# A change to a kernel

A Trainium2 kernel in raw Bass. Each change is traced through the code before it is run; then its result is given, and at the end why.

## The inputs

From the reference program:

~~~python
D_MODEL = 1024
BATCH = 1
SEQ = 512
DEPTH = 2
DEC_BATCH = 1
DEC_SEQ = 256
PAST_LEN = 128
N_META = 16
RMS_EPS = 1e-6
NEG = -1e30
M_HEADS = 4
M_DK = 128
M_DV = 256
M_CHUNK = 64
M_PAD = M_CHUNK - N_META
M_QK_W = M_HEADS * M_DK
M_V_W = M_HEADS * M_DV
M_IN_W = 2 * M_QK_W + 2 * M_V_W + 4 * M_HEADS
D_HEADS = 8
D_HD = 64
D_QK_W = D_HEADS * 2 * D_HD
D_V_W = D_HEADS * 2 * D_HD
D_IN_W = 2 * D_QK_W + D_V_W
ROPE_THETA = 500000.0
ROPE_DIM = D_HD // 4
Q_BLOCK = 128
FF = -(-8 * D_MODEL // (3 * 256)) * 256
N_M_LAYERS = (DEPTH + 1) // 2
N_D_LAYERS = DEPTH // 2
kernel_name = "hybrid_bidir_mlstm_diffattn_encoder"
_drawn_inputs = setup_inputs
def setup_inputs(seed: int = 0) -> dict:
    key = jax.random.key(seed)
    ks = jax.random.split(key, 24)
    f32 = jnp.float32
    def nrm(k, shape, scale):
        return jax.random.normal(k, shape, f32) * scale
    fg_off = jnp.concatenate([jnp.zeros((M_HEADS,), f32), jnp.linspace(3.0, 6.0, M_HEADS, dtype=f32),
                              jnp.zeros((M_HEADS,), f32), jnp.linspace(3.0, 6.0, M_HEADS, dtype=f32)])
    return {
        "x_prompt": nrm(ks[0], (BATCH, SEQ, D_MODEL), 1.0),
        "x_sample": nrm(ks[1], (DEC_BATCH, DEC_SEQ, D_MODEL), 1.0),
        "meta_tokens": nrm(ks[2], (N_META, D_MODEL), 1.0),
        "norm_mix": 1.0 + nrm(ks[3], (DEPTH, D_MODEL), 0.05),
        "norm_ffn": 1.0 + nrm(ks[4], (DEPTH, D_MODEL), 0.05),
        "m_w_in": nrm(ks[5], (N_M_LAYERS, D_MODEL, M_IN_W), D_MODEL ** -0.5),
        "m_b_gate": fg_off[None, :] + nrm(ks[6], (N_M_LAYERS, 4 * M_HEADS), 0.1),
        "m_g_head": 1.0 + nrm(ks[7], (N_M_LAYERS, M_DV), 0.05),
        "m_w_out": nrm(ks[8], (N_M_LAYERS, M_V_W, D_MODEL), M_V_W ** -0.5),
        "d_w_in": nrm(ks[9], (N_D_LAYERS, D_MODEL, D_IN_W), D_MODEL ** -0.5),
        "d_g_q": 1.0 + nrm(ks[10], (N_D_LAYERS, D_HD), 0.05),
        "d_g_k": 1.0 + nrm(ks[11], (N_D_LAYERS, D_HD), 0.05),
        "d_lam_q1": nrm(ks[12], (N_D_LAYERS, D_HD), 0.1),
        "d_lam_k1": nrm(ks[13], (N_D_LAYERS, D_HD), 0.1),
        "d_lam_q2": nrm(ks[14], (N_D_LAYERS, D_HD), 0.1),
        "d_lam_k2": nrm(ks[15], (N_D_LAYERS, D_HD), 0.1),
        "d_g_sub": 1.0 + nrm(ks[16], (N_D_LAYERS, 2 * D_HD), 0.05),
        "d_w_out": nrm(ks[17], (N_D_LAYERS, D_V_W, D_MODEL), D_V_W ** -0.5),
        "ffn_w_in": nrm(ks[18], (DEPTH, D_MODEL, 2 * FF), D_MODEL ** -0.5),
        "ffn_w_out": nrm(ks[19], (DEPTH, FF, D_MODEL), FF ** -0.5),
    }
def setup_inputs(seed=0):
    import zlib
    import numpy as np
    out = dict(_drawn_inputs(seed))
    spreads = {}
    factors = {'d_lam_q2': 200.0, 'd_lam_q1': 2.996}
    for name, (base, spread) in spreads.items():
        noise = np.random.default_rng([zlib.crc32(name.encode()), seed]).standard_normal(out[name].shape)
        drawn = base * np.exp(spread * noise) if base else spread * noise
        out[name] = __import__('jax').numpy.asarray(drawn.astype(out[name].dtype))
    for name, factor in factors.items():
        out[name] = (out[name] * factor).astype(out[name].dtype)
    return out
~~~

## The kernel

This version passes the check below. Parts that the changes do not touch are left out, as marked.

~~~python
import math
from contextlib import ExitStack
import concourse.bass as bass
from concourse import mybir
F32 = mybir.dt.float32
F32R = mybir.dt.float32r
ALU = mybir.AluOpType
ACT = mybir.ActivationFunctionType
AX = mybir.AxisListType
P = 128
D = 1024
KT = D // P
META = 16
LENS = (META + 512, META + 256)
T = sum(LENS)
HT = T // 2
KP = KT // 2
SEGS = ((0, LENS[0] - META, META), (LENS[0] - META, T - 2 * META, LENS[0] + META))
TQ = T - 2 * META
# ... lines 20 to 23 left out
M_HEADS, M_DK, M_DV = 4, 128, 256
D_HEADS, D_HD = 8, 64
EPS = 1e-6
FAR = 1e30
LAMBDA_INIT = 0.8 - 0.6 * math.exp(-0.3)
ROPE_THETA, ROPE_DIM = 500000.0, D_HD // 4
TILES = [(s, t0, min(P, LENS[s] - a)) for s in (0, 1) for a in range(0, LENS[s], P)
# ... lines 31 to 36 stand in the diff
MIX0 = 0
OUT0 = MIX0 + 6 * M_HEADS
MIX1 = OUT0 + KT
OUT1 = MIX1 + 3 * D_HEADS
# ... lines 41 to 47 left out
YL_AT = {OUT0: 2 * M_HEADS, MIX1: 2 * M_HEADS, OUT1: 2 * M_HEADS + D_HEADS, FFN1: 2 * M_HEADS + D_HEADS}
# ... lines 49 to 147 left out
        self.eng, self.sem, self.base, self.n = eng, sem, 0, 0
# ... lines 149 to 160 left out
def trunk(nc, x_prompt, x_sample, meta_tokens, norm_mix, norm_ffn, m_w_in, m_b_gate, m_g_head, m_w_out,
# ... lines 162 to 164 left out
    with ctx:
        def sb(name, shape, dt=F32, where=None):
            return (where or ctx).enter_context(nc.sbuf_tensor(name, shape, dt))
        def sem(name):
            return ctx.enter_context(nc.semaphore(name))
# ... lines 170 to 182 left out
        ss = sb("ss", [P, NT])
        rs = sb("rs", [P, NT])
        epsc = small[:, 0:1]
        def place(at, *tensors):
            with ExitStack() as stack:
                if at:
                    sb(f"below_{tensors[0][0]}", [P, at // 4], F32, stack)
                return [sb(name, shape, dt, stack) for name, shape, dt in tensors]
# ... lines 191 to 193 left out
        SPLIT_X = 4 * 2 * KT * T
        xh, xl = place(0, ("xh", [P, KT, T], F32R), ("xl", [P, KT, T], F32R))
        yh, yl = place(Y_AT, ("yh", [P, KT, T], F32R), ("yl", [P, KT, T], F32R))
        spare, = place(Y_AT, ("spare", [P, 2, KT, T], F32))
        wk, = place(WK_AT, ("wk", [P, 9, T], F32))
        low_rows, = place(WK_AT, ("low_rows", [P, 2, T], F32R))
        wkf = wk[:, :, :].rearrange("p a b -> p (a b)")
        graw, gwh, gwl, prow = place(SPLIT_X, ("graw", [P, KT, 16], F32), ("gwh", [P, KT, P], F32R),
                                     ("gwl", [P, KT, P], F32R), ("prow", [NPAR, P], F32))
        vh, wt, ce, dd, rd, maskb = place(SPLIT_X, ("vh", [P, NT, M_DV + 2], F32R), ("wt", [P, 5, LENS[0] + P], F32),
                                   ("ce", [P, NT, 4], F32), ("dd", [P, 2, 2], F32), ("rd", [P, 2, 2], F32),
                                          ("maskb", [P, P], F32))
        wtl, = place(SPLIT_X + 4 * NT * (M_DV + 2), ("wtl", [P, 5, LENS[0] + P], F32R))
        vl_parts = [y[:, KT - 2:KT, :].rearrange("p a b -> p (a b)")[:, 0:len(tiles) * (M_DV + 2)]
                    .rearrange("p (i c) -> p i c", i=len(tiles)) for y, tiles in zip((yh, yl), OF_SEQ)]
        h_kept = nc.dram_tensor("h_kept", (P, KP, T), F32, kind="Internal").ap()
        h_first_kept = nc.dram_tensor("h_first_kept", (P, 2, T), F32, kind="Internal").ap()
        mrow, = place(WK_AT + 9 * ROW, ("mrow", [P, T], F32))
# ... lines 212 to 217 stand in the diff
            ("rsum", [P, NQ, 2], F32), ("ratio", [P, NQ], F32), ("lv", [P, 4, D_HD], F32), ("lam", [P, 8], F32),
            ("gsub", [P, 1], F32), ("gswap", [P, 2], F32), ("kd", [P, 2, 2 * META], F32))
        sx = [place(0, (f"sx{layer}", [P, KP * NPROD, 2, WIDTH[layer]], F32R))[0] for layer in range(2)]
        FX_AT = tuple(4 * 2 * NPROD * KP * w for w in WIDTH)
        fx = [place(FX_AT[layer], *((f"fx{layer}{odd}", [P, NPROD, 2, WIDTH[layer]], F32R) for odd in range(2)))
              for layer in range(2)]
        GU_AT = tuple(at + 4 * 2 * 2 * NPROD * w for at, w in zip(FX_AT, WIDTH))
        gt = [place(GU_AT[layer], *((f"gt{layer}{odd}", [P, 2 * WIDTH[layer]], F32) for odd in range(2))) for layer in range(2)]
        ut = [place(GU_AT[layer] + 4 * 4 * WIDTH[layer], *((f"ut{layer}{odd}", [P, 2 * WIDTH[layer]], F32) for odd in range(2)))
              for layer in range(2)]
        first_gate_up = [place(FX_AT[layer] + 4 * 2 * NPROD * WIDTH[layer], (f"gt_first{layer}", [P, 2 * WIDTH[layer]], F32),
                               (f"ut_first{layer}", [P, 2 * WIDTH[layer]], F32)) for layer in range(2)]
        w5h, w5l, raws = place(WK_AT + 7 * ROW + 192, ("w5h", [P, KP * P], F32R), ("w5l", [P, KP * P], F32R),
# ... lines 231 to 235 left out
        results, = place(0, ("results", [P, KT, TQ], F32))
        tsum, tsq, xe, xo, tx1, tx2 = zip(*(place(
            WK_AT, (f"tsum{layer}", [P, 2 * w], F32), (f"tsq{layer}", [P, 2 * w], F32), (f"xe{layer}", [P, 2 * w], F32),
            (f"xo{layer}", [P, 2 * w], F32), (f"tx1{layer}", [P, w], F32), (f"tx2{layer}", [P, w], F32))
            for layer, w in enumerate(WIDTH)))
        xe_other, sq_late = place(WK_AT + 4 * 5 * TQ, ("xe_other", [P, TQ], F32), ("sq_late", [P, TQ], F32))
        wrh, wrl = place(WK_AT + 9 * ROW - 2 * 4 * KT * P, ("wrh", [P, KT * P], F32R), ("wrl", [P, KT * P], F32R))
        ps = ctx.enter_context(nc.psum_tensor("ps", [P, 8, 512], F32))
        def pair(p, rows=P):
            return ps[0:rows, 2 * p:2 * p + 2, 0:HT]
        def flat(p):
            return ps[:, 2 * p:8 if p == 2 else 2 * p + 2, :].rearrange("p a b -> p (a b)")
# ... lines 248 to 310 left out
        def prob(i, c):
            at_col = PROBS + (2 * (i % 2) + c) * LENS[0]
            return wkf[:, at_col:at_col + LENS[0]]
        acc_o = ps[:, 5, P:2 * P]
        TAIL = LENS[0] - 512
        def scores_of(i):
            keys = LENS[Q_SEQ[i]]
            if keys <= 512:
                return ps[:, 1:3, 0:keys]
            base = 1024 - TAIL
            return ps[:, 0:4, :].rearrange("p a b -> p (a b)")[:, 0:2 * base].rearrange("p (c k) -> p c k", c=2)[:, :, 0:keys]
        square_sums = ps[:, 0, 2 * P:2 * P + 2 * (NQ + NT)]
        turn_bank = ps[:, 3, :]
# ... lines 324 to 353 left out
        out_read, hidden_ready = sem("out_read"), sem("hidden_ready")
        pair_summed, pair_high, pair_low = sem("pair_summed"), sem("pair_high"), sem("pair_low")
        sums_copied = [sem("sums_copied0"), sem("sums_copied1")]
# ... lines 357 to 362 stand in the diff
        xf_ready, tx_ready, sxh_ready, sxl_ready = sem("xf_ready"), sem("tx_ready"), sem("sxh_ready"), sem("sxl_ready")
        qsq_ready, qks_done, qk_root = sem("qsq_ready"), sem("qks_done"), sem("qk_root")
        lt_ready, lt_turned, kn_ready = sem("lt_ready"), sem("lt_turned"), sem("kn_ready")
        va_turned, va_ready = sem("va_turned"), sem("va_ready")
        sc_ready, nb_ready, probs_ready, a_ready = sem("sc_ready"), sem("nb_ready"), sem("probs_ready"), sem("a_ready")
        a_turned, at_ready, o_done, o_ready, osq_ready, oroot = (sem(n) for n in ("a_turned", "at_ready", "o_done", "o_ready", "osq_ready", "oroot"))
# ... lines 369 to 407 left out
        def _(sp):
            def weights(n, slot, src, k=KT):
                sp.wait_ge(w_split, n - 1)
                sp.dma_start(raw[:, slot, 0:k * P].rearrange("p (k c) -> p k c", k=k),
                             src).then_inc(raw_in[slot], 16)
# ... lines 413 to 459 left out
            for r in range(XT):
                src = x_prompt[0, r * P:(r + 1) * P, :] if r < 4 else x_sample[0, (r - 4) * P:(r - 3) * P, :]
                sp.dma_start(wkf[:, r * D:(r + 1) * D], src).then_inc(x_in[r], 16)
                if r == 0:
                    sp.dma_start(wkf[0:META, XT * D:(XT + 1) * D], meta_tokens).then_inc(meta_in, 16)
# ... lines 465 to 487 left out
            sp.wait_ge(s_ready, M_HEADS * NT)
            sp.wait_ge(h_first_stored, 16)
            sp.dma_start(h[:, 0:2, :], h_first_kept).then_inc(h_first_back, 16)
            sp.wait_ge(pv_done, M_HEADS * NT)
# ... lines 492 to 520 left out
        def _(pool):
# ... lines 522 to 531 left out
            for k in range(KT):
                pool.tensor_tensor(spread[1][:, k], source[:, k], spread[0][:, k].bitcast(F32),
                                   ALU.subtract).then_inc(gate_split, 1)
# ... lines 535 to 567 left out
            def low_parts(layer):
                for n, (s, j) in enumerate(ORDER):
                    pool.wait_ge(prod_hi, NF * layer + n + 1)
                    columns = k_tiles_of(s) * P
                    for c in pieces(columns):
                        ins = pool.tensor_tensor(slot_of(n, 1)[:, c], raw_of(n)[:, c], slot_of(n, 0)[:, c].bitcast(F32),
                                                 ALU.subtract)
# ... lines 575 to 585 left out
            def split_rest(q):
                n, part = REST1 + q, slice(q * 4 * P, (q + 1) * 4 * P)
                high, low = wrh[:, part], wrl[:, part]
                pool.wait_ge(o_turned, 2 * D_HEADS)
                pool.wait_ge(raw_in[q], 16 * (n // 2 + 1))
                for c in pieces(4 * P):
                    ins = pool.tensor_copy(high[:, c], raw[:, q, c])
                ins.then_inc(w_hi, 1)
                pool.wait_ge(w_hi, n + 1)
                for c in pieces(4 * P):
                    ins = pool.tensor_tensor(low[:, c], raw[:, q, c], high[:, c].bitcast(F32), ALU.subtract)
                ins.then_inc(w_split, 1)
            pool.wait_ge(prod_done, NF - 3)
            pool.wait_ge(w_hi, MIX1 + 1)
# ... lines 600 to 607 stand in the diff
                split(n, n % 2, n // 2 + 1)
                if n - MIX1 - 2 < 4 * N_PART - 2:
                    add_for_sum(1, n - MIX1 - 2)
# ... lines 611 to 623 left out
        def _(pe):
            def run_block(n, slot, p, xs=(xh, xl), k_tiles=KT, between={}, tokens="all", free=True, k0=0, k1=None,
# ... lines 626 to 630 left out
                parts = {"all": [(ps[:, 2 * p + half, 0:HT], half * HT, (half + 1) * HT) for half in range(2)],
                         "shared": [(flat(p)[:, a:b], META + a, META + b) for a, b in ((0, 512), (512, T - META))],
                         "inner": [(flat(p)[:, a:b], t, t + b - a) for a, b, t in SEGS],
                         "packed": [(flat(p)[:, a:b], a, b) for a, b, t in SEGS],
                         "first half": [(ps[:, 2 * p, 0:HT], 0, HT)],
                         "second half": [(ps[:, 2 * p + 1, 0:HT], HT, T)]}[tokens]
                for k in range(k0, k1 or k_tiles):
                    small = list(weave.get(k, ()))
                    for q, (w, x) in enumerate(((wh, xs[0]), (wh, xs[1]), (wl, xs[0]))):
                        for out, a, b in parts:
                            mm = pe.matmul(out, w[:, slot, k * P:(k + 1) * P], x[:, k, a:b], start=(k + q == 0),
                                           stop=(k == k_tiles - 1 and q == 2), skip_group_check=True)
# ... lines 643 to 649 left out
            def sum_squares(count):
                pe.wait_ge(sq_summed, KT * count)
                src = {1: wk[:, 6, :], 2: tsum[0][:, :], 3: wk[:, 3, :]}[count]
                parts = [(ps[:, 6 + half, 0:HT], half * HT, (half + 1) * HT) for half in range(2)]
# ... lines 654 to 659 left out
            def add_squares(src, first=False, last=False):
                for a, b, t in SEGS:
                    mm = pe.matmul(flat(3)[:, a:b], ones[:, :], src[:, a:b], start=first, stop=last,
                                   skip_group_check=True)
# ... lines 664 to 692 left out
            def product(layer, s, j, k0=0, k1=None):
# ... lines 694 to 708 left out
                for k in range(k0, k1 or tiles):
# ... lines 710 to 716 left out
                    for q, (low_w, low_x) in enumerate(((0, 0), (0, 1), (1, 0))):
                        x = (sx[layer][:, k * NPROD + j, low_x, :] if s in TILE_OF else
                             pair_factor(layer, OUT_PAIRS[OUT_OF[s][0]][0] + k, j, low_x))
                        mm = pe.matmul(product_bank(layer, s, j), slot_of(n, low_w)[:, k * P:(k + 1) * P], x,
                                       start=(j in OPENS and k + q == 0), stop=(k == tiles - 1 and q == 2),
                                       skip_group_check=True)
# ... lines 723 to 778 left out
            pe.transpose(ps[:, 5, 0:NPAR], prow[:, :], ident[0:NPAR, 0:NPAR]).then_inc(par_turned, 1)
# ... lines 780 to 801 left out
            def mlstm_head(hd, n, first=False, last=False):
# ... lines 803 to 824 left out
                def scores(j):
# ... lines 826 to 835 left out
                    for t, (k, q) in enumerate(((high_rows, high_rows), (high_rows, low_rows), (low_rows, high_rows))):
                        for a in range(0, LENS[s], columns):
                            mm = pe.matmul(flat(2)[0:tz, base + a:base + a + columns], k[:, 1, t0:t0 + tz],
                                           q[:, 0, START[s] + a:START[s] + a + columns], start=(t == 0), stop=(t == 2),
                                           skip_group_check=True)
                    mm.then_inc(s_ready, 1)
                def read_state(i):
# ... lines 843 to 848 left out
                    for d in range(2):
                        js = [j for j in tiles if (j <= i if d == 0 else j >= i)]
                        for j in js:
# ... lines 852 to 854 left out
                            high, low = weights_high(q, off + tz)[:, off:off + tz], wtl[:, q, off:off + tz]
                            for t, (w, v) in enumerate(((high, vh[:, j, :]), (high, vl(j)), (low, vh[:, j, :]))):
                                mm = pe.matmul(ps[0:tz, 4 + 2 * (i % 2) + d, 0:M_DV + 2], w, v,
                                               start=(j == js[0] and t == 0), stop=(j == js[-1] and t == 2),
                                               skip_group_check=True)
# ... lines 860 to 902 left out
            def square_sum(i):
                if i < NQ:
                    lhs = q_sq[:, i * P:(i + 1) * P]
                elif i < NQ + NT - 1:
                    t0 = TILES[i - NQ][1]
                    lhs = k_sq[:, t0:t0 + P]
                else:
                    lhs = k_sq[:, T - META:T]
                mm = pe.matmul(square_sums[0:lhs.shape[1], 2 * i:2 * i + 2], lhs, cst[:, COMP:COMP + 2],
                               start=True, stop=True, skip_group_check=True)
                if i == NQ - 1:
                    mm.then_inc(qks_done, 1)
            def key_sums(g, k, done=None):
# ... lines 916 to 919 left out
                keys = [lambda i=i: square_sum(i) for i in range(NQ, NQ + NT)]
# ... lines 921 to 924 left out
            def turn_key_roots(g, part):
# ... lines 926 to 930 left out
                for i in ((0, 1, 2, 3), (5, 6, 4, 7))[part]:
                    _, t0, tz = TILES[i]
                    mm = pe.transpose(turn_bank[:, t0 - base:t0 - base + tz], key_roots[0:tz, i * P:(i + 1) * P],
                                      ident[0:tz, 0:tz])
                mm.then_inc(lt_turned, 1)
            def turn_values(hd, n, part):
# ... lines 937 to 943 stand in the diff
                mm.then_inc(va_turned, 1)
            def turn_output(hd, odd, part):
# ... lines 946 to 950 left out
                for i in range(a, b):
                    mm = pe.transpose(turn_bank[:, (i - a) * P:(i - a + 1) * P], on(odd, i), ident)
                mm.then_inc(o_turned, 1)
            def attn_scores(hd, odd, i, first=False):
                s = Q_SEQ[i]
                keys = LENS[s]
# ... lines 957 to 961 left out
                def component(c, a, b):
                    rows = slice(D_HD * c, D_HD * (c + 1))
                    return pe.matmul(both[:, c, a:b], wk[rows, odd, i * P:(i + 1) * P],
                                     wk[rows, 2 + odd, START[s] + a:START[s] + b], start=True, stop=True)
                if keys > 512:
                    between = ps[:, 1, :].rearrange("p (c k) -> p c k", c=512 // TAIL)[:, 0:512 // TAIL:512 // TAIL - 1, :]
                    pe.matmul(between, wk[:, odd, i * P:(i + 1) * P], kd[:, odd, :], start=True, stop=True,
                              skip_group_check=True)
# ... lines 970 to 975 left out
            def turn_attention(hd, i, first):
# ... lines 977 to 979 left out
                for q, j in enumerate(OF_SEQ[Q_SEQ[i]]):
                    sz = TILES[j][2]
                    dst = ps[:, 4, q * P:(q + 1) * P] if sz == P else ps[0:sz, 5, 0:P]
                    mm = pe.transpose(dst, prob(i, 0)[:, q * P:q * P + sz], ident)
# ... lines 984 to 996 stand in the diff
                    if k0 == 0:
                        pe.wait_ge(acc_free, n)
# ... lines 999 to 1089 left out
            def rest(q, t, p):
                if t == 0:
                    pe.wait_ge(w_split, REST1 + q + 1)
                for k in range(EARLY_K, KT):
                    col = (4 * q + 2 * (k - EARLY_K) + t) * P
                    for w, x, part in ((wrh, yh, 0), (wrh, yl, 1), (wrl, yh, 2)):
                        for a, b, _ in SEGS:
                            mm = pe.matmul(flat(p)[:, a:b], w[:, col:col + P], x[:, k, a:b],
                                           start=(k == EARLY_K and part == 0), stop=(k == KT - 1 and part == 2),
                                           skip_group_check=True)
                mm.then_inc((rest_done, block_done)[t], 1)
            pe.wait_ge(probs_ready, D_HEADS * 2 * NQ)
# ... lines 1102 to 1124 left out
        def _(ve):
# ... lines 1126 to 1129 left out
            def evacuate_shared(n, p, dst):
                ve.wait_ge(block_done, n + 1)
                ve.tensor_tensor(dst[:, META:T], flat(p)[:, 0:T - META], rstd[:, META:T], ALU.mult)
                ve.tensor_tensor(dst[:, 0:META], flat(p)[:, 512:512 + META], rstd[:, 0:META], ALU.mult).then_inc(acc_free, 1)
# ... lines 1134 to 1141 left out
            def split_low(src, dst_h, dst_l, ready, done):
                ve.wait_ge(yh_ready, ready)
                ve.tensor_tensor(dst_l, src, dst_h.bitcast(F32), ALU.subtract).then_inc(done, 1)
# ... lines 1145 to 1174 left out
            def combinations(layer, at):
# ... lines 1176 to 1181 left out
                def low(j, src):
                    ve.wait_ge(sxh_ready, done + j + 1)
                    ve.tensor_tensor(sx[layer][:, k * NPROD + j, 1, :], src,
                                     sx[layer][:, k * NPROD + j, 0, :].bitcast(F32), ALU.subtract).then_inc(sxl_ready, 1)
# ... lines 1186 to 1194 left out
                ve.tensor_tensor(n1, xev[:, first], xev[:, second], ALU.subtract).then_inc(tx_ready, 1)
# ... lines 1196 to 1205 left out
                ve.scalar_tensor_tensor(n2, n1, -1.0, xod[:, second], ALU.mult, ALU.subtract).then_inc(tx_ready, 1)
                ve.tensor_tensor(xev[:, second], xod[:, second], xev[:, second], ALU.subtract).then_inc(tx_ready, 1)
# ... lines 1208 to 1215 left out
                ve.scalar_tensor_tensor(xod[:, first], n2, -1.0, xod[:, first], ALU.mult, ALU.subtract).then_inc(tx_ready, 1)
# ... lines 1217 to 1242 left out
            def low_and_squares(i):
                m, c = LAST_ORDER[i], i + KT * 2
                ve.wait_ge(xh_ready, KT + i + 1)
                ve.scalar_tensor_tensor(xl[:, m, :], h[:, m, :], par[:, MIXN + KT + m:MIXN + KT + m + 1],
                                        xh[:, m, :].bitcast(F32), ALU.mult, ALU.subtract).then_inc(xl_ready, 1)
# ... lines 1248 to 1253 left out
            def ffn(layer):
# ... lines 1255 to 1291 left out
                def even_difference(f):
                    gate, up = gate_up(layer, f)
                    ve.wait_ge(hidden_ready, hidden_done(layer, f))
                    ve.tensor_tensor(gate[:, second], up[:, first], up[:, second], ALU.subtract).then_inc(pair_summed, 1)
                def odd_differences(f):
# ... lines 1297 to 1299 left out
                    ve.scalar_tensor_tensor(pair_source(layer, b, T2), gate0[:, second], -1.0, up1[:, second],
                                            ALU.mult, ALU.subtract).then_inc(pair_summed, 1)
                    ve.tensor_tensor(gate1[:, second], up1[:, second], up0[:, second], ALU.subtract).then_inc(pair_summed, 1)
                def last_difference(f):
# ... lines 1304 to 1307 left out
                    ve.scalar_tensor_tensor(up0[:, first], pair_source(layer, b, T2), -1.0, up1[:, first],
                                            ALU.mult, ALU.subtract).then_inc(pair_summed, 1)
                def low(b, j):
                    ve.wait_ge(pair_high, pair_done(layer, b, j))
                    ve.tensor_tensor(pair_factor(layer, b, j, 1), pair_source(layer, b, j),
                                     pair_factor(layer, b, j, 0).bitcast(F32), ALU.subtract).then_inc(pair_low, 1)
                def add_out(s, j):
# ... lines 1315 to 1320 left out
                    ve.tensor_tensor(part, part, product_bank(layer, s, j),
                                     ALU.add if result_of(s, j)[0] >= 4 else ALU.subtract).then_inc(out_read, 1)
# ... lines 1323 to 1386 left out
            def fold_half(k, half):
                a, b = half * HT, (half + 1) * HT
                ve.wait_ge((half_xh, xh_ready)[half], k + 1)
                ve.scalar_tensor_tensor(xl[:, k, a:b], h[:, k, a:b], par[:, MIXN + k:MIXN + k + 1], xh[:, k, a:b].bitcast(F32),
                                        ALU.mult, ALU.subtract).then_inc((half_xl, xl_ready)[half], 1)
# ... lines 1392 to 1401 left out
            for s in range(2):
                ve.tensor_copy(h[:, :, START[s]:START[s] + META],
                               ps[:, 4, 0:KT * META].rearrange("p (k c) -> p k c", k=KT)).then_inc(h_ready, 1)
            ve.wait_ge(par_turned, 1)
            ve.tensor_copy(par[:, :], ps[:, 5, 0:NPAR]).then_inc(par_ready, 1)
# ... lines 1407 to 1440 left out
            for s in range(2):
# ... lines 1442 to 1445 left out
                for d in range(2):
                    src, dst = slice(32 + 64 * d, 36 + 64 * d), slice(64 * d, 64 * d + M_HEADS)
# ... lines 1448 to 1452 left out
            for s in range(2):
                for d in range(2):
                    rows = slice(64 * d, 64 * d + M_HEADS)
# ... lines 1456 to 1459 left out
            def mlstm_head(hd, n, first=False):
# ... lines 1461 to 1466 left out
                def query_key_lows():
                    for x in range(2):
                        ve.wait_ge(qk_high, hd * 2 + (x + 1))
                        ve.tensor_tensor(low_rows[:, x, :], wk[:, x, :], high_rows[:, x, :].bitcast(F32),
                                         ALU.subtract).then_inc(qk_low, 1)
# ... lines 1472 to 1499 left out
                def state_weights_low(j):
# ... lines 1501 to 1503 left out
                    rows = P if first and q == 4 else tz
                    ve.tensor_tensor(wtl[0:rows, q, 0:columns], wt[0:rows, q, 0:columns],
                                     weights_high(q, columns)[0:rows, :].bitcast(F32), ALU.subtract).then_inc(wtl_ready, 1)
                def values_low():
                    def low(a, b, rows, at_col, part):
                        ve.tensor_tensor(part[0:rows, :, 0:M_DV],
                                         flat(2)[0:rows, at_col:at_col + (b - a) * M_DV].rearrange("p (i c) -> p i c", i=b - a),
                                         vh[0:rows, a:b, 0:M_DV].bitcast(F32), ALU.subtract).then_inc(vl_ready, 1)
                    ve.wait_ge(vn_ready, hd * 3 + 1)
                    low(0, 4, P, 0, vl_parts[0][:, 0:4, :])
                    ve.wait_ge(vn_ready, hd * 3 + 3)
                    low(5, 7, P, 4 * M_DV, vl_parts[1][:, 0:2, :])
                    low(4, 5, META, 6 * M_DV, vl_parts[0][:, 4:5, :])
                    low(7, 8, META, 7 * M_DV, vl_parts[1][:, 2:3, :])
# ... lines 1518 to 1603 left out
            def invert_key_roots(g, odd):
# ... lines 1605 to 1607 left out
                ve.tensor_copy(key_roots.rearrange("p (i f) -> p i f", i=2 * NT),
                               qkr[:, odd, 2 * NQ:].unsqueeze(2).to_broadcast([P, 2 * NT, D_HD])).then_inc(lt_ready, 1)
# ... lines 1610 to 1615 left out
            def normalise_k(g, odd, x, part):
                a, b = ((0, TILES[4][1]), (TILES[4][1], T))[part]
                rows, keys, at_col = ((slice(D_HD, P), slice(0, TAIL), slice(TAIL, 2 * TAIL)),
                                      (slice(0, D_HD), slice(512, LENS[0]), slice(0, TAIL)))[part]
                ve.wait_ge(lt_turned, g * 2 + (part + 1))
                v.wait()
                v(ve.tensor_tensor(kd[rows, odd, at_col], turn_bank[rows, keys.start - a:keys.stop - a], x[rows, keys], ALU.mult))
                v.wait()
                ve.tensor_tensor(x[:, a:b], turn_bank[:, 0:b - a], x[:, a:b], ALU.mult)\
# ... lines 1625 to 1631 left out
            def combine(hd, i):
                keys = LENS[Q_SEQ[i]]
                ve.wait_ge(probs_ready, hd * (2 * NQ) + (2 * i + 2))
                v(ve.reciprocal(rsum[:, i, :], sums[:, i, :]))
                v.wait()
                v(ve.scalar_tensor_tensor(ratio[:, i:i + 1], sums[:, i, 0:1], lam[:, 7:8], rsum[:, i, 1:2],
                                          ALU.mult, ALU.mult))
# ... lines 1639 to 1644 stand in the diff
            def scale_output(hd, odd):
                ve.wait_ge(oroot, hd + 1)
                v(ve.reciprocal(rs[:, 0:NQ], rs[:, 0:NQ]))
# ... lines 1648 to 1652 left out
            def deliver(hd, part):
# ... lines 1654 to 1658 left out
                ve.scalar_tensor_tensor(tile_of(yl, hd)[:, a:b], turn_bank[:, 0:b - a], gsub[:, 0:1],
                                        tile_of(yh, hd)[:, a:b].bitcast(F32), ALU.mult, ALU.subtract)\
                  .then_inc((ol_ready, yl_ready)[part], 1)
# ... lines 1662 to 1687 stand in the diff
                    evacuate_inner(n + 1, 3, qx, False)
                maxima(hd, odd, 4)
                output(hd, odd, 2)
                if not last:
# ... lines 1692 to 1697 stand in the diff
                maxima(hd, odd, 5)
                if not last:
                    normalise_k(hd + 1, even, kx, 0)
                output(hd, odd, 3)
                if not last:
                    invert_query_roots(hd + 1, even)
# ... lines 1704 to 1709 stand in the diff
                    maxima(hd + 1, even, 0)
                if not first:
# ... lines 1712 to 1736 left out
            with ve.Fori(0, (D_HEADS - 2) // 2) as it:
                v.loop_start(it, A_PER)
                for sub in range(2):
# ... lines 1740 to 1745 stand in the diff
                deliver(D_HEADS - 1, part)
            for k in range(KP):
# ... lines 1748 to 1750 left out
        def _(sc):
            def high(src, dst, ready, done=yh_ready):
                sc.wait_ge(yt_ready, ready)
                sc.sem_inc(scalar_passed, 1)
                sc.activation(dst, src, ACT.Copy).then_inc(done, 1)
            def root(count):
                sc.wait_ge(norm_sum, count)
                dst, src = (two(rstd[:, :]), pair(3)) if count < 4 else (rstd[:, 0:TQ], packed_acc(3))
                sc.activation(dst, src, ACT.Sqrt, bias=epsc, scale=1.0 / D).then_inc(norm_root, 1)
            def high_part(layer, n):
# ... lines 1761 to 1771 left out
                sc.activation(slot_of(n, 0)[:, 0:columns], raw_of(n)[:, 0:columns], ACT.Copy).then_inc(prod_hi, 1)
            def product_copy(layer, f, j):
# ... lines 1774 to 1784 left out
                sc.activation(dst, product_bank(layer, s, j), ACT.Copy).then_inc(copy_ready, 1)
            def high_of_pair(layer, b, j):
# ... lines 1787 to 1798 left out
                sc.activation(pair_factor(layer, b, j, 0), pair_source(layer, b, j), ACT.Copy).then_inc(pair_high, 1)
            def combinations(layer, at):
# ... lines 1801 to 1816 left out
                def with_gain(m, dst):
# ... lines 1818 to 1826 left out
                    sc.activation(dst[:, :], h[:, m, 0:2 * w], ACT.Copy, scale=gain).then_inc(xf_ready, 1)
                def high(j, src):
                    sc.activation(sx[layer][:, k * NPROD + j, 0, :], src, ACT.Copy).then_inc(sxh_ready, 1)
# ... lines 1830 to 1887 left out
            def lambda_loads():
                sc.wait_ge(prod_split, NF - 3)
                for q, src in enumerate((d_lam_q1, d_lam_k1, d_lam_q2, d_lam_k2)):
                    sc.dma_start(lv[:, q, :], src.to_broadcast([P, D_HD])).then_inc(lam_in, 16)
# ... lines 1892 to 1898 left out
            def copy_result(t):
# ... lines 1900 to 1902 left out
                sc.activation(results[:, m, half_of(1, half)], ps[:, bank, 0:WIDTH[1]], ACT.Copy).then_inc(out_copied, 1)
# ... lines 1904 to 1963 left out
            for at_row, src in ((MIXN, norm_mix.rearrange("l (k p) -> (l k) p", p=P)),
                                (FFNN, norm_ffn.rearrange("l (k p) -> (l k) p", p=P)),
                                (GHEAD, m_g_head[0].rearrange("(k p) -> k p", p=P)), (GSUB, d_g_sub)):
                sc.dma_start(prow[at_row:at_row + src.shape[0], :], src).then_inc(params_in, 16)
            for at_row, src in ((GQ, d_g_q), (GK, d_g_k)):
                for c in range(2):
                    sc.dma_start(prow[at_row:at_row + 1, c * D_HD:(c + 1) * D_HD], src).then_inc(params_in, 16)
# ... lines 1971 to 1976 left out
            def keep_x(r, tiles):
                sc.wait_ge(x_turned, r + 1)
                t0 = META + r * P if r < 4 else LENS[0] + META + (r - 4) * P
                sc.activation(h[:, tiles, t0:t0 + P],
                              flat(X_PAIR[r % 2]).rearrange("p (k c) -> p k c", k=KT)[:, tiles, :],
                              ACT.Copy).then_inc(x_kept_odd, 1)
# ... lines 1983 to 2016 left out
            def query_key_high(n, x):
                sc.wait_ge(acc_free, n + (x + 1))
                sc.activation(high_rows[:, x, :], wk[:, x, :], ACT.Copy).then_inc(qk_high, 1)
# ... lines 2020 to 2026 left out
            def mlstm_head(hd, n, first=False):
# ... lines 2028 to 2030 left out
                for d in range(2):
                    sc.activation(two(wk[:, 2 + d, :]), pair(2 + d), ACT.Copy).then_inc(mrep_ready, 1)
                if not first:
                    query_key_high(n, 1)
                def values():
                    sc.wait_ge(v_turned, hd + 1)
                    sc.activation(vh[:, 0:4, 0:M_DV], flat(2)[:, 0:4 * M_DV].rearrange("p (i c) -> p i c", i=4),
                                  ACT.Copy).then_inc(vn_ready, 1)
                    sc.activation(vh[:, 5:7, 0:M_DV], flat(2)[:, 4 * M_DV:6 * M_DV].rearrange("p (i c) -> p i c", i=2),
                                  ACT.Copy).then_inc(vn_ready, 1)
                    sc.activation(vh[0:META, 4:8:3, 0:M_DV],
                                  flat(2)[0:META, 6 * M_DV:8 * M_DV].rearrange("p (i c) -> p i c", i=2),
                                  ACT.Copy).then_inc(vn_ready, 1)
                def decays(j):
# ... lines 2045 to 2048 left out
                    rows = wt[0:tz, q, :]
# ... lines 2050 to 2058 left out
                def state_weights_high(j):
# ... lines 2060 to 2062 left out
                    rows = P if first and q == 4 else tz
                    sc.activation(weights_high(q, columns)[0:rows, :], wt[0:rows, q, 0:columns], ACT.Copy).then_inc(wth_ready, 1)
# ... lines 2065 to 2072 left out
                for j in OF_SEQ[0]:
# ... lines 2074 to 2078 left out
                for j in OF_SEQ[0]:
                    state_weights_high(j)
                for i in OF_SEQ[0]:
                    squares(i)
                for j in OF_SEQ[1]:
                    decays(j)
                for j in OF_SEQ[1]:
                    state_weights_high(j)
                for i in OF_SEQ[1]:
# ... lines 2088 to 2093 left out
                for c in range(2):
                    high(wk[:, c, :], yh[:, bass.ds(hd * 2 + c, 1), :].rearrange("p a b -> p (a b)"), hd * 2 + (c + 1))
# ... lines 2096 to 2104 left out
            def key_query_roots(g):
                sc.wait_ge(qks_done, g + 1)
                end = 2 * (NQ + NT - 1)
                for rows, a, b in ((P, 0, end), (META, end, end + 2)):
                    ins = sc.activation(qk2[0:rows, a:b], square_sums[0:rows, a:b], ACT.Sqrt,
                                        bias=epsc[0:rows, :], scale=1.0 / D_HD)
# ... lines 2111 to 2114 left out
            def values(g, odd, part):
                sc.wait_ge(va_turned, g * 2 + (part + 1))
                src = turn_bank.rearrange("p (i c) -> p i c", i=4)
                if part == 0:
# ... lines 2119 to 2125 stand in the diff
                    sc.wait_ge(nb_ready, hd * NQ + (i + 1))
                    sc.activation(prob(i, c)[:, 0:keys], scores_of(i)[:, c, :], ACT.Exp, bias=nb[:, i, c:c + 1],
                                  scale=qkr[:, odd, 2 * i + c:2 * i + c + 1], accum_out=sums[:, i, c:c + 1]).then_inc(probs_ready, 1)
# ... lines 2129 to 2136 stand in the diff
                    sc.wait_ge(osq_ready, hd * NQ + i)
                sc.activation(junk, on(odd, i), ACT.Square, accum_out=oss[:, odd, i:i + 1]).then_inc(osq_ready, 1)
            def deliver(hd, part):
# ... lines 2140 to 2142 left out
                sc.activation(tile_of(yh, hd)[:, a:b], turn_bank[:, 0:b - a], ACT.Copy, scale=gsub[:, 0:1])\
# ... lines 2144 to 2187 left out
            sc.wait_ge(attn_zeroed, 2)
# ... lines 2189 to 2223 left out
~~~

## The check

Each version is built for the chip and then run in the instruction-level simulator with its race detector on. The run must end, and the outputs must be finite and agree with the reference within bounds. A version can fail by a data race, a semaphore race, a deadlock, NaN or inf, wrong values, a read of memory that it has not written, or a refusal by the build. The simulator fills memory that was never written with NaN and refuses most reads of bytes that still belong to an earlier tile. The race detector takes semaphore waits and drains, with what follows from them, as order. Queue order serves between TensorE's matmuls and transposes, except in the row-tile case below; on another engine it does not order a compute instruction's write after an earlier compute instruction's read, whatever the distance. It also counts as data races, when nothing orders them, two engines on one PSUM bank and 32-partition quadrant, reads included; two matmuls from different row tiles of one tiling mode into one bank and quadrant; and two Pool instructions in which different Q7 cores both read or both write the same 16 partitions, the cores being counted from each operand's start partition. A wait on an engine's compute instruction covers its earlier compute instructions. Most reads of SBUF or PSUM bytes last written under another tensor's name are refused, padding included.

## Change 1, to the kernel above

~~~diff
--- before.py
+++ after.py
@@ -31,6 +31,8 @@
          for t0 in (sum(LENS[:s]) + a,)]
 START = (0, LENS[0])
 OF_SEQ = ([0, 1, 2, 3, 4], [5, 6, 7])
+SHORT = (4, 7)
+HIGH_AGAIN, LOW_ROWS = slice(32, 32 + META), slice(64, 64 + META)
 NT = len(TILES)
 NQ = TQ // P
 Q_SEQ = (0, 0, 0, 0, 1, 1)
@@ -212,6 +214,7 @@
         cq, ck, sq, sk, va, at = place(
             SPLIT_X, ("cq", [P, LENS[0]], F32), ("ck", [P, LENS[0]], F32), ("sq", [P, LENS[0]], F32),
             ("sk", [P, LENS[0]], F32), ("va", [P, 2, NT, P], F32), ("at", [P, 2, 5, P], F32))
+        va_r, at_r = place(SPLIT_X + 4 * 4 * LENS[0], ("va_r", [P, 2, NT, P], F32R), ("at_r", [P, 2, 5, P], F32R))
         qk2, qkr, oss, mx, nb, sums, rsum, ratio, lv, lam, gsub, gswap, kd = place(
             WK_AT + 9 * ROW, ("qk2", [P, 2 * (NQ + NT)], F32), ("qkr", [P, 2, 2 * (NQ + NT)], F32),
             ("oss", [P, 2, NQ], F32), ("mx", [P, NQ, 2], F32), ("nb", [P, NQ, 2], F32), ("sums", [P, NQ, 2], F32),
@@ -357,6 +360,7 @@
         sums_added = [sem("sums_added0"), sem("sums_added1")]
         sums_second = [sem("sums_second0"), sem("sums_second1")]
         sums_fourth = [sem("sums_fourth0"), sem("sums_fourth1")]
+        va_low, at_short, at_low = sem("va_low"), sem("at_short"), sem("at_low")
         maskb_in, attn_zeroed = sem("maskb_in"), sem("attn_zeroed")
         squares_taken = sem("squares_taken")
         copy_ready, sum_ready, um_ready, g_ready = sem("copy_ready"), sem("sum_ready"), sem("um_ready"), sem("g_ready")
@@ -600,8 +604,8 @@
             for c in pieces(KT * P):
                 ins = pool.tensor_tensor(wl[:, 0, c], raw[:, 0, c], wh[:, 0, c].bitcast(F32), ALU.subtract)
             ins.then_inc(w_split, 1)
-            for x in (at[:, :, :, :], va[:, :, :, :]):
-                pool.memset(x, 0.0).then_inc(attn_zeroed, 1)
+            for x in (at_r[:, :, 4, :], va_r[:, :, 4:8:3, :]):
+                pool.memset(x.bitcast(F32), 0.0).then_inc(attn_zeroed, 1)
             pool.wait_ge(prod_done, NF)
             split(MIX1 + 1, 1, MIX1 // 2 + 1)
             for n in range(MIX1 + 2, OUT1):
@@ -937,7 +941,7 @@
                 if part == 0:
                     pe.wait_ge(acc_free, n)
                 else:
-                    pe.wait_ge(va_ready, hd * 3 + 1)
+                    pe.wait_ge(va_ready, hd * 4 + 1)
                 for q, i in enumerate(((0, 1, 2, 3), (5, 6, 4, 7))[part]):
                     _, t0, tz = TILES[i]
                     mm = pe.transpose(turn_bank[0:tz, q * P:(q + 1) * P], v_raw[:, t0:t0 + tz], ident)
@@ -984,13 +988,16 @@
                 mm.then_inc(a_turned, 1)
             def attend(hd, odd, i):
                 pe.wait_ge(at_ready, hd * NQ + (i + 1))
+                pe.wait_ge(at_low, hd * NQ + (i + 1))
                 if i == 0:
-                    pe.wait_ge(va_ready, hd * 3 + 3)
-                js = OF_SEQ[Q_SEQ[i]]
-                for q, j in enumerate(js):
-                    mm = pe.matmul(acc_o, at[:, i % 2, q, :], va[:, odd, j, :],
-                                   start=(q == 0), stop=(j == js[-1]), skip_group_check=True)
-                mm.then_inc(o_done, 1)
+                    pe.wait_ge(va_ready, hd * 4 + 4)
+                    pe.wait_ge(va_low, hd + 1)
+                *full, short = OF_SEQ[Q_SEQ[i]]
+                for q, j in enumerate(full):
+                    pe.matmul(acc_o, at[:, i % 2, q, :], va[:, odd, j, :], start=(q == 0), stop=False,
+                              skip_group_check=True)
+                pe.matmul(acc_o, at_r[:, i % 2, 4, :], va_r[:, odd, short, :], start=False, stop=True,
+                          skip_group_check=True).then_inc(o_done, 1)
             def head(hd, odd, n, first=False, last=False):
                 even = 1 - odd
                 def keys_block(k0, k1):
@@ -1639,6 +1646,15 @@
                 v.wait()
                 ve.scalar_tensor_tensor(prob(i, 0)[:, 0:keys], prob(i, 1)[:, 0:keys], ratio[:, i:i + 1],
                                         prob(i, 0)[:, 0:keys], ALU.mult, ALU.add).then_inc(a_ready, 1)
+            def values_low(hd, odd):
+                ve.wait_ge(va_ready, hd * 4 + 4)
+                ve.tensor_tensor(va_r[HIGH_AGAIN, odd, 4:8:3, :],
+                                 turn_bank.rearrange("p (i c) -> p i c", i=4)[0:META, 2:4, :],
+                                 va_r[0:META, odd, 4:8:3, :].bitcast(F32), ALU.subtract).then_inc(va_low, 1)
+            def turned_low(hd, i):
+                ve.wait_ge(at_short, hd * NQ + (i + 1))
+                ve.tensor_tensor(at_r[LOW_ROWS, i % 2, 4, :], ps[0:META, 5, 0:P], at_r[0:META, i % 2, 4, :].bitcast(F32),
+                                 ALU.subtract).then_inc(at_low, 1)
             def output(hd, odd, i):
                 ve.wait_ge(o_done, hd * NQ + (i + 1))
                 ve.tensor_scalar(on(odd, i), acc_o, rsum[:, i, 0:1], None, ALU.mult).then_inc(o_ready, 1)
@@ -1662,26 +1678,32 @@
             def head(hd, odd, n, first=False, last=False):
                 even = 1 - odd
                 qx, kx = wk[:, even, 0:TQ], wk[:, 2 + even, :]
+                if not first:
+                    turned_low(hd - 1, NQ - 1)
                 combine(hd, 0)
                 maxima(hd, odd, 1)
                 if not first:
                     output(hd - 1, even, NQ - 1)
                 combine(hd, 1)
+                values_low(hd, odd)
                 if last:
                     add_tile(OUT1, EARLY[0], 3)
                 else:
                     evacuate(n, 3, kx)
+                turned_low(hd, 0)
                 maxima(hd, odd, 2)
                 output(hd, odd, 0)
                 if not last:
                     ve.wait_ge(acc_free, n + 1)
                     rope_start(1, kx)
+                turned_low(hd, 1)
                 combine(hd, 2)
                 maxima(hd, odd, 3)
                 output(hd, odd, 1)
                 if not last:
                     rope_end(1, kx, hd + 1)
                 combine(hd, 3)
+                turned_low(hd, 2)
                 if last:
                     add_tile(OUT1 + 1, EARLY[1], 3)
                 else:
@@ -1692,6 +1714,7 @@
                     ve.wait_ge(acc_free, n + 2)
                     rope_start(0, qx)
                     rope_end(0, qx, hd + 1)
+                turned_low(hd, 3)
                 combine(hd, 4)
                 if not last:
                     invert_key_roots(hd + 1, even)
@@ -1704,6 +1727,7 @@
                     normalise_k(hd + 1, even, kx, 1)
                 if not first:
                     scale_output(hd - 1, even)
+                turned_low(hd, 4)
                 if last:
                     add_tile(OUT1 + 2, EARLY[2], 3)
                 else:
@@ -1740,6 +1764,7 @@
                     head(it * 2 + (1 + sub), 1 - sub, it * 6 + (MIX1 + 6 + 3 * sub))
             v.loop_end((D_HEADS - 2) // 2, A_PER)
             head(D_HEADS - 1, 1, None, last=True)
+            turned_low(D_HEADS - 1, NQ - 1)
             output(D_HEADS - 1, 1, NQ - 1)
             scale_output(D_HEADS - 1, 1)
             for part in range(2):
@@ -2119,7 +2144,8 @@
                     sc.activation(va[:, odd, 0:4, :], src, ACT.Copy).then_inc(va_ready, 1)
                 else:
                     sc.activation(va[:, odd, 5:7, :], src[:, 0:2, :], ACT.Copy).then_inc(va_ready, 1)
-                    sc.activation(va[0:META, odd, 4:8:3, :], src[0:META, 2:4, :], ACT.Copy).then_inc(va_ready, 1)
+                    for rows in (slice(0, META), LOW_ROWS):
+                        sc.activation(va_r[rows, odd, 4:8:3, :], src[0:META, 2:4, :], ACT.Copy).then_inc(va_ready, 1)
             def exps(hd, odd, i):
                 keys = LENS[Q_SEQ[i]]
                 for c in range(2):
@@ -2129,8 +2155,10 @@
             def turned(hd, i):
                 sc.wait_ge(a_turned, hd * NQ + (i + 1))
                 full = len(OF_SEQ[Q_SEQ[i]]) - 1
-                sc.activation(at[:, i % 2, 0:full, :], ps[:, 4, 0:full * P].rearrange("p (q c) -> p q c", q=full), ACT.Copy)
-                sc.activation(at[0:META, i % 2, full, :], ps[0:META, 5, 0:P], ACT.Copy).then_inc(at_ready, 1)
+                sc.activation(at_r[0:META, i % 2, 4, :], ps[0:META, 5, 0:P], ACT.Copy).then_inc(at_short, 1)
+                sc.activation(at_r[HIGH_AGAIN, i % 2, 4, :], ps[0:META, 5, 0:P], ACT.Copy)
+                sc.activation(at[:, i % 2, 0:full, :], ps[:, 4, 0:full * P].rearrange("p (q c) -> p q c", q=full),
+                              ACT.Copy).then_inc(at_ready, 1)
             def squared(hd, odd, i):
                 sc.wait_ge(o_ready, hd * NQ + (i + 1))
                 if i:
~~~

### Trace

1. Hunks in order.
- `SHORT`, `HIGH_AGAIN` = partitions 32:48, `LOW_ROWS` = 64:80.
- `va_r`, `at_r`: F32R tensors placed at `SPLIT_X + 4*4*LENS[0]`.
- New semaphores `va_low`, `at_short`, `at_low`.
- Pool memsets now cover `at_r[:, :, 4, :]` and `va_r[:, :, 4:8:3, :]` only.
- PE `turn_values` part 1 waits `va_ready >= hd*4+1`.
- PE `attend` gains waits on `at_low` and `va_low`; the short tile is a matmul on `at_r`/`va_r`.
- Vector gains `values_low` (reads `turn_bank`, bank 3) and `turned_low` (reads `ps[0:META, 5, 0:P]`, bank 5).
- Five hunks place these calls in Vector's `head` and after the last head.
- ScalarE `values` part 1 copies the short tiles twice; `va_ready` rises 4 per head.
- ScalarE `turned` now does: bank 5 copy (`at_short`), second bank 5 copy, bank 4 copy (`at_ready`).

2. Placement. cq, ck, sq, sk take 4 × 528 × 4 = 8448 bytes, which equals `4*4*LENS[0]`. So `va_r` overlays `va` (8192 bytes) and `at_r` overlays `at` (5120 bytes). No space is added.

3. Names and first writes. `attend` reads `at[..., q]` for the full tiles only: q = 0..3 for sequence 0, q = 0..1 for sequence 1. `turned` writes `at[:, i%2, 0:full]` under that name. `va` tiles 0–3, 5 and 6 are written under `va`. Slot 4 of `at_r` and tiles 4, 7 of `va_r` are zeroed on all 128 partitions under their own names. Sequence 1 now uses slot 4 instead of slot 2, for both write and read. Every read has a writer under the same name.

4. Arithmetic. Rows 0:16 give at_hi·va_hi. Rows 32:48 give at_hi·va_lo, since `at_r[HIGH_AGAIN]` is the high copy and `va_r[HIGH_AGAIN]` the difference. Rows 64:80 give at_lo·va_hi. All other rows are zero. This is the three-term split in one K=128 matmul, and the values agree.

5. Legality. `turned_low` has one PSUM input and one SBUF input, so the one-PSUM-input limit holds and there are no two SBUF inputs in different quadrants. Outputs start at partitions 32 and 64, both quadrant starts. Pool memsets SBUF through an F32 view. On an F32R matmul closing a group opened by F32 matmuls, the Trainium skill does not say.

6. Counts. `va_ready`: part 0 adds 1, part 1 adds 1 + 2, total 4. Head 0 waits for 1 and 4; head 7 waits for 29 and 32. `at_short`, `at_low` and `at_ready` each rise 6 per head. `turned_low` runs for (hd,0)..(hd,4) inside head hd, and (hd,5) at the start of the next head or after the last one. That makes 48 calls, and the last waits for 7·6+6 = 48. `va_low` rises once per head. The counts match.

7. Bank 5 between ScalarE and Vector. Is the second ScalarE copy ordered against `turned_low`? The ScalarE lines are:
`sc.activation(at_r[0:META, ...], ps[0:META, 5, 0:P], ...).then_inc(at_short, 1)`
`sc.activation(at_r[HIGH_AGAIN, ...], ps[0:META, 5, 0:P], ACT.Copy)`, which has no increment.
Vector does `ve.wait_ge(at_short, hd*NQ+(i+1))` and then reads `ps[0:META, 5, 0:P]`.
That wait covers the first copy and earlier ScalarE work, not the second copy, which is issued after it. The second copy is first covered by `at_ready`, which `turned_low` does not wait on. In the other direction, `turned` waits only on `a_turned`, which comes before both reads.

8. Could an earlier Vector wait imply `at_ready` for the same tile? For hd=0, i=0, Vector's preceding work is `combine(0,0)`, `maxima(0,..,1)`, `combine(0,1)`, `values_low` and `evacuate`. `output(0,..,0)` waits `o_done >= 1`, which follows `at_ready >= 1`, but it stands after `turned_low(0,0)`. It has to, because `attend` needs `at_low`. `combine(0,1)` waits `probs_ready >= 4`; that would cover `turned(0,0)` only if ScalarE issued `exps(0,1)` after it. ScalarE's head order is left out.

9. The last call depends least on that order. `turned_low(7,5)` waits `at_short >= 48`. The final `probs_ready` value of 96 comes from `exps(7,5)`, which must precede `turned(7,5)`: `a_turned` 48 needs `combine(7,5)`, which needs those exps. Later ScalarE increments (`osq_ready` of tile 5, `oroot` of head 7) need `o_ready` 48, which follows this call. The last printed `o_done` wait before it is `output(7,..,3)` (46); tile 4 gives at most 47. Neither reaches `at_ready` 48. The same holds for `turned_low(hd-1, 5)` at the very start of each middle head. No printed line orders the pair.

10. Consequence. Both engines read bank 5, partitions 0–15, so quadrant 0. The Trainium skill, page "PSUM — Partial Sum Buffer", states that two engines on one bank and quadrant collide, a ScalarE read against a VectorE read included. The check counts this as a data race whatever the timing, since only waits give order. When Vector is already waiting on `at_short`, its read also starts just as the second copy runs.

11. `values_low` on bank 3. The wait `va_ready >= hd*4+4` covers all of ScalarE's `values` reads and the write of `va_r[0:META]`. Is PE's next use of `turn_bank` ordered after Vector's read? `attend(hd,0)` waits `va_low`, which orders the PE work that follows it. The waits of `turn_key_roots` and `turn_output` are left out, so any bank 3 write before `attend(hd,0)` cannot be decided.

12. PE against `turned_low` on bank 5. `acc_o` shares bank 5, and `attend(i)` waits `at_low` i+1 before writing, which closes that pair. The next transpose into `ps[0:sz, 5, 0:P]` has its waits left out. It is ordered if it follows `attend(i)` or `combine(i+1)` issued after `turned_low(i)`. For i=0 and i=2, `combine(i+1)` stands before `turned_low(i)`, so this is a possible second race.

13. Reuse of SBUF. Vector rewrites `at_r[LOW_ROWS, i%2]` after `at_short`, which follows `a_turned` from PE. That covers `attend(i-2)` if it was issued earlier; the order is not printed. `turned_low` reads `at_r[0:META]` after `at_short`, and ScalarE's rewrite at i+2 rests on the same left-out chain.

14. Deadlock. `turned_low(0,0)` needs `a_turned` 1, which needs `a_ready` 1 from `combine(0,0)`, issued earlier. Each `turned_low(hd,i)` stands before `output(hd,i)` for the printed positions. A cycle through `evacuate` or `values_low` would need PE's order, which is left out. None shows in the printed lines.

15. Weighing. Names, counts and values hold. The unordered pair of bank 5 reads, ScalarE's second copy against Vector's `turned_low`, follows from printed lines. It likely appears at head 0 and has no printed cover at tile 5 of any head. A build refusal or a deadlock is possible only through unseen lines or unstated rules. The forecast is a data race, a PSUM bank conflict on bank 5, quadrant 0.

Verdict before the run: it fails with a data race (chance of passing: 7 in 100).

### Result

The version failed with a data race.

~~~text
PsumBankConflict: PSUM bank conflict (core 0): DVE READ(ps) and the earlier Activation READ(ps) both use PSUM bank 5, partitions 0-31, and nothing orders them: the earlier instruction is Activation instruction #826 and engine DVE is only synchronized with Activation instructions through #825.
Prior Instruction I-21057 : ACT Activation out=[dt.float32r@at_r_set+41472:[[1280, 16], [1, 128]]] in=[dt.float32@ps_set+2560:[[4096, 16], [1, 128]], 0, 1, 0] func=ActivationFunctionType.Copy 
Current Instruction I-17186 : DVE TensorTensor wait:S[at_short]>=1 out=[dt.float32r@at_r_set+82432:[[1280, 16], [1, 128]]] in=[dt.float32@ps_set+2560:[[4096, 16], [1, 128]], dt.float32@at_r_set+512:[[1280, 16], [1, 128]]] op=AluOpType.subtract  update:S[at_low]++1
~~~

## Trying a fix

Step 7 found this: Activation #826 is the `HIGH_AGAIN` copy, one past the counted #825, and DVE I-17186 waits only `at_short>=1`. Both read bank 5, partitions 0-31. Counting `at_short` on the second copy covers both reads; `va_ready` already counts every copy `values_low` needs.

~~~diff
--- before.py
+++ after.py
@@ -2156,6 +2156,6 @@
                 sc.wait_ge(a_turned, hd * NQ + (i + 1))
                 full = len(OF_SEQ[Q_SEQ[i]]) - 1
-                sc.activation(at_r[0:META, i % 2, 4, :], ps[0:META, 5, 0:P], ACT.Copy).then_inc(at_short, 1)
-                sc.activation(at_r[HIGH_AGAIN, i % 2, 4, :], ps[0:META, 5, 0:P], ACT.Copy)
+                sc.activation(at_r[0:META, i % 2, 4, :], ps[0:META, 5, 0:P], ACT.Copy)
+                sc.activation(at_r[HIGH_AGAIN, i % 2, 4, :], ps[0:META, 5, 0:P], ACT.Copy).then_inc(at_short, 1)
                 sc.activation(at[:, i % 2, 0:full, :], ps[:, 4, 0:full * P].rearrange("p (q c) -> p q c", q=full),
                               ACT.Copy).then_inc(at_ready, 1)
~~~

The wait on `at_short` now covers the second copy and the first before it, so both ScalarE reads of bank 5 precede `turned_low`. The count stays at one per tile, 48 in all, and no new wait can close a cycle. The remaining risk is step 12: the next transpose into bank 5 may lack order after `turned_low`, which rests on left-out PE lines. A pass is somewhat likelier than not. Chance of passing: 66 in 100.

The patched version passed the check.

The pass confirms that counting `at_short` on the second copy orders the reported pair; the patched version was not run on a chip. The patch cures the fault and adds no order beyond what is needed: it gives up only the overlap of `turned_low` with that copy and keeps the whole change. `values_low` needs no such mend. The forecast's risk about left-out PE lines drew no report from the check. Both instructions of the pair read only partitions 0-15; the message names the quadrant, 0-31, that holds them.

## Why change 1 failed

The rule is that accesses of two engines to one PSUM bank and quadrant must be ordered, reads included. The check says so, and the Trainium skill, "PSUM — Partial Sum Buffer", agrees. Before the change, ScalarE's read of the turned tile carried `at_ready`; the printed VectorE reader of bank 5 in the attention code, `output`, came after `o_done`, which follows it. A chip would likely be harmed (not run): that page reports collision errors and wrong data when such reads overlap.

The trace in hindsight. Step 7 decided it. Step 1 miscounts: four hunks, not five, place the new calls in Vector's code, and the fifth Vector hunk only defines the two helpers; nothing rests on that count. Step 10 says that only waits give order, but the check also takes drains; no drain is printed between the pair. The first run settles step 8, which rested on the left-out ScalarE order: the pair is unordered already at head 0, tile 0. For the same reason step 15 claims too much when it says that the unordered pair follows from printed lines. Steps 9, 11, 12, 13 and 14 also leaned on left-out lines. The patched version keeps the bank 3 read, the transposes into bank 5, the Vector call order and the F32R closing matmul, so the check raises none of the doubts in steps 5 and 11 to 14; that settles nothing about the chip.

To carry over. When a change lets a second engine access a PSUM bank and quadrant, check that something orders it against every access of the other engine there. Where a wait on that engine is to give the order, put the increment it counts on the last access that has to come first, or on a later compute instruction or an explicit drain of that engine. A copy issued after the counted instruction is not covered by that wait, even when both accesses are reads.
